# Conditioned transformer layer: gated unit, block attention, seven-product feed-forward

A Trainium2 kernel in Tile, and a series of changes to it. Each change is traced through the code, then its result is given.

The kernel first walks four quarters of 512 rows: it forms the modulated input as hi/lo float32r pairs in the `hbuf` slots, stores them to `h_d`, and multiplies them with the gated-unit weights on the tensor engine. The attention half reads the pairs back through `a_steps`, adds a bias table loaded from `bs_d`, and mixes its output with the gated unit's. The feed-forward part forms seven products over 2×2 splits, staged through `ht_d`, `ac_d` and `wdg_d`, and sums them into the `y` tiles before the last normalisation. The large float32 products are built from matmuls over hi and lo parts, three of them in `mm3`. The `Ring` objects only choose which slice is used next; the order between a writer and a reader of the same bytes comes from dependencies that the scheduler traces in code order.

## The inputs

The reference program's inputs, by name, type and shape:

~~~text
x: float32 [1, 2048, 1024]
c: float32 [1, 1024]
rel_bias: float32 [32, 8]
w_ada: float32 [1, 1024, 6144]
b_ada: float32 [1, 6144]
w_in: float32 [1, 1024, 1792]
b_in: float32 [1, 1792]
attn_sinks: float32 [1, 8]
gmlp_ln_g: float32 [1, 512]
gmlp_ln_b: float32 [1, 512]
gmlp_w_s: float32 [1, 8, 128, 128]
gmlp_b_s: float32 [1, 8, 128]
attn_out_g: float32 [1, 512]
gmlp_out_g: float32 [1, 512]
w_out: float32 [1, 1024, 1024]
ln1_g: float32 [1, 1024]
ln1_b: float32 [1, 1024]
w_gate_up: float32 [1, 1024, 5632]
w_down: float32 [1, 2816, 1024]
ln2_g: float32 [1, 1024]
ln2_b: float32 [1, 1024]
~~~

## The kernel

This version passes the check below. Parts that the changes do not touch are left out, as marked.

~~~python
import math
from contextlib import ExitStack
import concourse.bass as bass
import concourse.tile as tile
from concourse import mybir
from concourse.masks import make_identity
from concourse._compat import with_exitstack
F32 = mybir.dt.float32
F32R = mybir.dt.float32r
U32 = mybir.dt.uint32
AF = mybir.ActivationFunctionType
ALU = mybir.AluOpType
AX = mybir.AxisListType
P = 128
S = 2048
D = 1024
KC = 8
NQ = 4
TQ = 512
NT = 16
NF = 22
WB = 255
ALPHA = 2.0 ** 0.25
EPS = 1e-5
NEG = -1e30
class Ring:
    def __init__(self, items):
        self.items = list(items)
        self.i = 0
    def __call__(self):
        t = self.items[self.i % len(self.items)]
        self.i += 1
        return t
class Arena:
    def __init__(self, first):
        self.parts = [(0, first)]
    def extend(self, at, t):
        self.parts.append((at, t))
    def __getitem__(self, key):
        p, c = key
        at, t = [x for x in self.parts if x[0] <= c.start][-1]
        assert c.stop - at <= t.shape[1]
        return t[p, c.start - at:c.stop - at]
@with_exitstack
def tile_layer(ctx, tc, xT, x, cT, wada_ss, wada4, bada_p, bada_g, win_g, win_a,
               bin_p, bin_g, sinks, rel, onehot, lng, lnb, wsT, tri, bsT, wout, outg,
               ln1g, ln1b, wgu, wd, ln2g, ln2b, out):
    nc = tc.nc
    V, A, G, T, SY = nc.vector, nc.scalar, nc.gpsimd, nc.tensor, nc.sync
    statics = ctx.enter_context(tc.tile_pool(name="statics", bufs=1))
    smalls = ctx.enter_context(tc.tile_pool(name="smalls", bufs=4))
    psp = ctx.enter_context(tc.tile_pool(name="psp", bufs=1, space=bass.MemoryType.PSUM))
    dram = ctx.enter_context(tc.tile_pool(name="dram", bufs=1, space=bass.MemoryType.DRAM))
    NR = 37376
    NA = 20480
    NS = 24576
    NFP = 8704
    NF0 = 4096
    F = Arena(statics.tile([P, NF0], F32, name="F"))
    right = {}
    def right_tiles(name, *sizes):
        if "pool" in right:
            right["pool"].__exit__(None, None, None)
        right["pool"] = tc.tile_pool(name=name, bufs=1, side="right", reuse_waits="tile")
        pool = right["pool"].__enter__()
        return [pool.tile([P, n], dt, name=f"{name}{i}") for i, (n, dt) in enumerate(sizes)]
    F.extend(NF0, right_tiles("fa", (NFP - NF0, F32))[0])
    RAW = statics.tile([P, 4096], F32, name="RAW")
    G1B = statics.tile([P, D], F32, name="G1B")
    G2B = statics.tile([P, D], F32, name="G2B")
    ident = statics.tile([P, P], F32, name="ident")
    ones = statics.tile([P, P], F32, name="ones")
    CS = statics.tile([P, 192], F32, name="CS")
    PS = [psp.tile([P, 512], F32, name=f"PS{i}") for i in range(8)]
    gm_d = dram.tile([S, 512], F32, name="gm_d")
    at_d = dram.tile([NT, P, 512], F32, name="at_d")
    x1_d = dram.tile([S, D], F32, name="x1_d")
    ht_d = dram.tile([2, 7, P, 4, 512], F32, name="ht_d")
    ac_d = dram.tile([7, 8, P, 11 * P], F32, name="ac_d")
    wdg_d = dram.tile([NF, P, D], F32, name="wdg_d")
    bs_d = dram.tile([8, P * WB], F32, name="bs_d")
    h_d = dram.tile([NQ, KC, P, 1024], F32, name="h_d")
    raw = Ring([RAW[:, i * 1024:(i + 1) * 1024] for i in range(4)])
    def small(n, tag):
        return smalls.tile([P, n], F32, tag=tag, name=tag)
    cpos = [0]
    def const(n):
        r = CS[:, cpos[0]:cpos[0] + n]
        cpos[0] += n
        return r
    make_identity(nc, ident)
    V.memset(ones, 1.0)
    c_in, c_s = const(8), const(8)
    bap = const(32)
    mod = const(32)
    ssqa, ssqg, ra, rg, rt = const(16), const(16), const(16), const(16), const(16)
    expo = const(8)
    SY.dma_start(c_in, cT)
    A.activation(c_s, c_in, AF.Silu)
    V.memset(expo[:, 0:4], -0.5)
    V.memset(expo[:, 4:8], 0.5)
    CS2 = statics.tile([P, 32], F32, name="CS2")
    R = Arena(statics.tile([P, NA], F32R, name="R"))
    mid_pool = tc.tile_pool(name="mid", bufs=1)
    R.extend(NA, mid_pool.__enter__().tile([P, NS - NA], F32R, name="R1"))
    bs2 = CS2[:, 0:8]
    sink, nsink = CS2[:, 8:16], const(8)
    bqk = CS2[:, 16:22]
    og = CS2[:, 22:30]
    def split_hi(hi, src, eng=None, **kw):
        (eng or A).activation(hi, src, AF.Copy, **kw)
    def split_lo(lo, src, hi, eng=None):
        (eng or V).tensor_tensor(lo, src, hi.bitcast(F32), op=ALU.subtract)
    def mm3(ps, lh, ll, rh, rl, start, stop, **kw):
        T.matmul(ps, lh, rh, start=start, stop=False, **kw)
        T.matmul(ps, lh, rl, start=False, stop=False, **kw)
        T.matmul(ps, ll, rh, start=False, stop=stop, **kw)
    f0 = 0
    def fal(n):
        nonlocal f0
        r = F[:, f0:f0 + n]
        f0 += n
        assert f0 <= NFP, f0
        return r
    ur = Ring([fal(2048)])
    bgb = fal(1024)
    lngb = fal(512)
    lnbb = fal(512)
    sqr = Ring([fal(512) for _ in range(3)])
    early = fal(6 * 512)
    xgr = Ring([early[:, i * 512:(i + 1) * 512] for i in range(5)])
    gsq = early[:, 2560:3072]
    accs = Ring([z[:, i * 256:(i + 1) * 256] for z in (lngb, lnbb, early[:, 2048:2560]) for i in range(2)])
    wgv = [(R[:, k * 512:(k + 1) * 512], R[:, 4096 + k * 512:4096 + (k + 1) * 512]) for k in range(KC)]
    wgu_ = [(R[:, 8192 + k * 512:8192 + (k + 1) * 512], R[:, 12288 + k * 512:12288 + (k + 1) * 512])
            for k in range(KC)]
    def hslot(k):
        o = 16384 + k * 1024
        return R[:, o:o + 512], R[:, o + 512:o + 1024], R[:, o:o + 1024]
    hbuf = [hslot(k) for k in range(8)]
    sc1, sh1, sc2, sh2 = mod[:, 0:8], mod[:, 8:16], mod[:, 16:24], mod[:, 24:32]
    RS = [RAW[:, i * 1024:(i + 1) * 1024] for i in range(4)]
    rx_ = Ring(RS[0:2])
    rw_ = Ring(RS[2:4])
    def load(r, src):
        SY.dma_start(r, src)
        return r
    def load_x(q, pr, r=None):
        return load(rx_() if r is None else r, xT[q, pr])
    def make_h(q, hT, k, r, first=False):
        h = r[:, (k % 2) * 512:(k % 2) * 512 + 512]
        if first:
            V.tensor_scalar(h, h, sc1[:, k:k + 1], sh1[:, k:k + 1], op0=ALU.mult, op1=ALU.add)
        else:
            A.activation(h, h, AF.Identity, bias=sh1[:, k:k + 1], scale=sc1[:, k:k + 1])
        hi, lo, both = hT[k]
        split_hi(hi, h)
        split_lo(lo, h, hi)
        SY.dma_start(h_d[q, k], both.bitcast(F32))
    def load_wg(j, dst, pr, eng, r):
        r = load(r, win_g[j * 4 + pr])
        for i in range(2):
            hi, lo = dst[2 * pr + i]
            src = r[:, i * 512:(i + 1) * 512]
            split_hi(hi, src)
            split_lo(lo, src, hi, eng)
    def ada_ss(k):
        av = accs()
        ps = PS[7][:, 0:2]
        if k == 0:
            SY.dma_start(bap, bada_p)
            V.tensor_scalar(bap[:, 0:8], bap[:, 0:8], 1.0, None, op0=ALU.add)
            V.tensor_scalar(bap[:, 16:24], bap[:, 16:24], 1.0, None, op0=ALU.add)
        ru = load(ra0(), wada_ss[k, 1])
        r = load(ra0(), wada_ss[k, 0])
        for rc in range(4):
            w = r[:, rc * 256:(rc + 1) * 256]
            if rc == 0:
                V.tensor_scalar(av, w, c_s[:, 0:1], None, op0=ALU.mult)
            else:
                V.scalar_tensor_tensor(av, w, c_s[:, rc:rc + 1], av, op0=ALU.mult, op1=ALU.add)
        for j in range(2):
            for rc in range(4):
                T.matmul(ps[:, j:j + 1], ru[:, rc * 256 + j * 128:rc * 256 + (j + 1) * 128],
                         c_s[:, 4 + rc:5 + rc], start=rc == 0, stop=False)
            T.matmul(ps[:, j:j + 1], av[:, j * 128:(j + 1) * 128], ones[:, 0:1], start=False, stop=True)
        V.tensor_tensor(mod.rearrange("p (j k) -> p k j", j=4)[:, k, 0:2], ps,
                        bap.rearrange("p (j k) -> p k j", j=4)[:, k, 0:2], op=ALU.add)
    def gelu(o, ps, bias):
        xg = xgr()
        V.tensor_tensor(xg, ps, bias, op=ALU.add)
        o = xg if o is None else o
        A.activation(o, xg, AF.Gelu_apprx_tanh)
        return o
    def gv_post(ps, t):
        v = gelu(None, ps, bgb[:, 0:512])
        v3 = v.rearrange("p (g c) -> p g c", g=8)
        s1, s2, rs = small(8, "s1"), small(8, "s2"), small(8, "rs")
        V.tensor_reduce(s1, v3, axis=AX.X, op=ALU.add)
        V.tensor_scalar(s1, s1, 1.0 / 64.0, None, op0=ALU.mult)
        G.tensor_tensor(v3, v3, s1[:, :, None].to_broadcast([P, 8, 64]), op=ALU.subtract)
        sq = sqr()
        A.activation(sq, v, AF.Square)
        V.tensor_reduce(s2, sq.rearrange("p (g c) -> p g c", g=8), axis=AX.X, op=ALU.add)
        V.tensor_scalar(s2, s2, 1.0 / 64.0, EPS, op0=ALU.mult, op1=ALU.add)
        G.tensor_tensor(rs, s2, expo[:, 0:1].to_broadcast([P, 8]), op=ALU.pow)
        G.tensor_tensor(v3, v3, rs[:, :, None].to_broadcast([P, 8, 64]), op=ALU.mult)
        G.tensor_tensor(v, v, lngb, op=ALU.mult)
        V.tensor_tensor(v, v, lnbb, op=ALU.add)
        hi, lo = vn[0][:, t * 512:(t + 1) * 512], vn[1][:, t * 512:(t + 1) * 512]
        split_hi(hi, v)
        split_lo(lo, v, hi)
    dense = Ring(PS[0:6])
    gate = Ring(PS[6:8])
    def proj(ps, hT, t, k, w):
        hi, lo, _ = hT[k]
        mm3(ps, hi[:, t * 128:(t + 1) * 128], lo[:, t * 128:(t + 1) * 128], w[k][0], w[k][1],
            k == 0, k == KC - 1)
    def gating(q, u):
        u3 = u.rearrange("p (t c) -> p t c", t=4)
        vh = vn[0].rearrange("p (t c) -> p t c", t=4)
        vl = vn[1].rearrange("p (t c) -> p t c", t=4)
        for gp in range(0, 8, 2):
            ps = gate()
            for j in range(2):
                g = gp + j
                ps3 = ps[:, j * 256:(j + 1) * 256].rearrange("p (t c) -> p t c", t=4)
                cs = slice(g * 64, (g + 1) * 64)
                gs = slice(g * 128, (g + 1) * 128)
                mm3(ps3, wsh[:, gs], wsl[:, gs], vh[:, :, cs], vl[:, :, cs], True, True)
            for j in range(2):
                g = gp + j
                ps3 = ps[:, j * 256:(j + 1) * 256].rearrange("p (t c) -> p t c", t=4)
                cs = slice(g * 64, (g + 1) * 64)
                V.scalar_tensor_tensor(u3[:, :, cs], ps3, bs2[:, g:g + 1], u3[:, :, cs],
                                       op0=ALU.add, op1=ALU.mult)
        for t in range(4):
            A.activation(gsq, u3[:, t, :], AF.Square, accum_out=ssqg[:, q * 4 + t:q * 4 + t + 1])
        SY.dma_start(gm_d[q * 512:(q + 1) * 512, :].rearrange("(t p) c -> p t c", p=P), u3)
    u = ur()
    start_pool = tc.tile_pool(name="start", bufs=1)
    st_ = start_pool.__enter__().tile([P, NR - NS], F32, name="st")
    fr = [st_[:, o:o + 1024] for o in range(0, 12288, 1024)]
    ra0 = Ring(RS + [G1B, G2B, bgb] + fr[10:12])
    xr0 = Ring(fr[6:10])
    wr0 = Ring(fr[2:6])
    gr0 = Ring(fr[0:2])
    tiles0 = [dense() for _ in range(6)]
    hT = hbuf[0:8]
    rx0 = {}
    def prep0(k):
        ada_ss(k)
        if k % 2 == 0:
            rx0[k // 2] = load_x(0, k // 2, xr0())
        make_h(0, hT, k, rx0[k // 2], True)
        if k % 2 == 0:
            load_wg(0, wgv, k // 2, V, wr0())
            load_wg(1, wgu_, k // 2, V, gr0())
    prep0(0)
    relx, ohx = sqr.items[0][0:32, 0:8], sqr.items[0][0:32, 256:512]
    bstage = [ur.items[0][:, h * 256:h * 256 + WB] for h in range(8)]
    SY.dma_start(relx, rel)
    SY.dma_start(ohx[:, 0:WB], onehot)
    for h in range(8):
        ps = PS[6][:, 0:WB]
        T.matmul(ps, relx[:, h:h + 1].to_broadcast([32, P]), ohx[:, 0:WB], start=True, stop=True)
        A.activation(bstage[h], ps, AF.Copy, scale=8.0)
    for k in range(KC):
        if k + 1 < KC:
            prep0(k + 1)
        for t in range(6):
            proj(tiles0[t], hT, t % 4, k, wgv if t < 4 else wgu_)
    for h in range(8):
        SY.dma_start(bs_d[h].rearrange("(p w) -> p w", w=WB), bstage[h])
    start_pool.__exit__(None, None, None)
    late_pool = tc.tile_pool(name="late", bufs=1)
    R.extend(NS, late_pool.__enter__().tile([P, NR - NS], F32R, name="R2"))
    hbuf += [hslot(k) for k in range(8, 14)]
    hring = Ring(hbuf[8:] + hbuf[:8])
    vn = (R[:, 30720:32768], R[:, 32768:34816])
    wsh, wsl = R[:, 34816:35840], R[:, 35840:36864]
    SY.dma_start(bgb, bin_g.to_broadcast([P, 1024]))
    SY.dma_start(lngb, lng.to_broadcast([P, 512]))
    SY.dma_start(lnbb, lnb.to_broadcast([P, 512]))
    SY.dma_start(bs2, bsT)
    SY.dma_start(sink, sinks.to_broadcast([P, 8]))
    V.tensor_scalar(nsink, sink, -1.0, None, op0=ALU.mult)
    SY.dma_start(bqk, bin_p)
    SY.dma_start(og, outg)
    r = rw_()
    SY.dma_start(r, wsT)
    r2 = rw_()
    SY.dma_start(r2[:, 0:128], tri)
    V.tensor_scalar(r2[:, 0:128], r2[:, 0:128], 2.0, None, op0=ALU.mult)
    r3 = r.rearrange("p (g t) -> p g t", g=8)
    G.tensor_tensor(r3, r3, r2[:, None, 0:128].to_broadcast([P, 8, 128]), op=ALU.mult)
    split_hi(wsh, r)
    split_lo(wsl, r, wsh, G)
    ahT = [hbuf[(k + 4) % 8] for k in range(KC)]
    woff = [0, 2048, 4096, 6144, 8192, 10240]
    wa = [(R[:, o:o + 1024], R[:, o + 1024:o + 2048]) for o in woff]
    def load_wa(i):
        r = rw_()
        SY.dma_start(r, win_a[i])
        hi, lo = wa[i]
        split_hi(hi, r)
        split_lo(lo, r, hi, G if i % 2 else V)
    def h_steps(q, hT):
        rr_ = {}
        def step(k):
            if k == 0:
                rr_[0] = load_x(q, 0)
                rr_[1] = load_x(q, 1)
            make_h(q, hT, k, rr_[k // 2])
            if k % 2 == 1 and k // 2 + 2 < 4:
                rr_[k // 2 + 2] = load_x(q, k // 2 + 2)
        return step
    def a_steps(q):
        return lambda k: SY.dma_start(ahT[k][2].bitcast(F32), h_d[q, k])
    def ada_piece(v, rc, dst):
        r = rw_()
        SY.dma_start(r, wada4[v, rc])
        if rc == 0:
            V.tensor_scalar(dst, r, c_s[:, 0:1], None, op0=ALU.mult)
        else:
            V.scalar_tensor_tensor(dst, r, c_s[:, rc:rc + 1], dst, op0=ALU.mult, op1=ALU.add)
    def ada_bcast(acc, j, bank):
        r = rw_()
        SY.dma_start(r, bada_g[j:j + 1, :].to_broadcast([P, D]))
        for h in range(2):
            ps = bank()
            T.matmul(ps, ones, acc[:, h * 512:(h + 1) * 512], start=True, stop=True)
            V.tensor_tensor(acc[:, h * 512:(h + 1) * 512], ps, r[:, h * 512:(h + 1) * 512], op=ALU.add)
    def ada_part(acc, dst, bias, bank):
        ps = bank()
        for k in range(KC):
            T.matmul(ps[:, k:k + 1], acc[:, k * 128:(k + 1) * 128], ones[:, 0:1], start=True, stop=True)
        V.tensor_tensor(dst, ps[:, 0:8], bias, op=ALU.add)
    ada_list = [(v, rc) for v in range(3) for rc in range(8)]
    def ada_next():
        if not ada_list:
            return
        v, rc = ada_list.pop(0)
        dst = G2B if v else G1B
        ada_piece(v, rc, dst)
        if rc == 7:
            if v == 0:
                ada_bcast(G1B, 0, banks[0])
            else:
                ada_part(G2B, (None, sc2, sh2)[v], bap[:, 8 + 8 * v:16 + 8 * v], banks[0])
    banks = [gate]
    pend = None
    for q in range(NQ):
        nhT = [hring() for _ in range(KC)] if q < NQ - 1 else ahT
        nstep = h_steps(q + 1, nhT) if q < NQ - 1 else a_steps(0)
        nfree = 6 if q < NQ - 1 else 4
        if q > 0:
            u = ur()
        order = [4, 5, 0, 1, 2, 3, 6, 7] if q == 0 else range(8)
        for n_, i in enumerate(order):
            t = i % 4
            w = wgv if i < 4 else wgu_
            if n_ < nfree:
                nstep(n_)
            if q == 0 and i < 6:
                ps = tiles0[i]
            else:
                ps = dense()
                for k in range(KC):
                    proj(ps, hT, t, k, w)
                    if i == 7 and q < NQ - 1 and k < 2:
                        nstep(6 + k)
                    if i == 7 and q == NQ - 1 and k >= 4:
                        nstep(k)
            if i == 0 and pend is not None:
                gating(*pend)
            if i < 4:
                gv_post(ps, t)
            else:
                gelu(u[:, t * 512:(t + 1) * 512], ps, bgb[:, 512:1024])
            if q == NQ - 1 and i >= 4:
                load_wa(i - 4)
        pend = (q, u)
        hT = nhT
    pend1 = pend
    f0 = 0
# ... lines 387 to 414 left out
    VB = 33664
    vring = Ring([[R[:, o:o + 192] for o in (VB + i * 384, VB + i * 384 + 192, VB + 768, VB + 960)]
                  for i in range(2)])
    def two(t):
        return t.rearrange("p (j c) -> p j c", j=3)[:, 0:3:2, :]
    halves = (slice(0, 64), slice(64, 128))
    def evac_k(q, ps):
        c = slice((1 + 4 * (q % 2)) * 128, (5 + 4 * (q % 2)) * 128)
        for kv in range(2):
            src, b = ps[halves[kv], :], bqk[halves[kv], 0:1]
            A.activation(khh[kv][halves[kv], c], src, AF.Identity, bias=b)
            A.activation(khh[kv][halves[1 - kv], c], src, AF.Identity, bias=b)
            V.scalar_tensor_tensor(klo[kv][halves[kv], c], src, b, khh[kv][halves[kv], c].bitcast(F32),
                                   op0=ALU.add, op1=ALU.subtract)
        if q > 0 and q % 2 == 0:
            for t in khh + klo:
                V.tensor_copy(t[:, 0:128], t[:, 1024:1152].bitcast(F32))
    def evac_q(qs, g, ps):
        for kv in range(2):
            src, b = ps[halves[kv], :], bqk[halves[kv], 2 + g:3 + g]
            dst = qs[kv * 4 + g]
            A.activation(dst[halves[kv], :], src, AF.Identity, bias=b)
            V.scalar_tensor_tensor(dst[halves[1 - kv], :], src, b, dst[halves[kv], :].bitcast(F32),
                                   op0=ALU.add, op1=ALU.subtract)
# ... lines 439 to 511 left out
    def unit_av(q, bl, kv, st, p3):
# ... lines 513 to 527 left out
        return ph, pl, oh, ol
    def unit_av2(q, bl, kv, av):
        blk = q * 4 + bl
        ph, pl, oh, ol = av
# ... lines 532 to 535 left out
        for i, (lh, rh) in enumerate(ms):
            T.matmul(psav, lh, rh, start=(kv == 0 and i == 0), stop=(kv == 1 and i == len(ms) - 1))
        if kv == 0:
            return
        o = outr()
        A.activation(o, psav, AF.Copy)
        sq = sqa()
        A.activation(sq, psav, AF.Square)
# ... lines 544 to 547 left out
    def unit_ss(blk, ss):
        tp = trr()
        T.matmul(tp[:, 0:1], ss, ones[:, 0:1], start=True, stop=True)
        V.tensor_copy(ssqa[:, blk:blk + 1], tp[:, 0:1])
        if blk % 4 == 3:
            c4 = slice(blk - 3, blk + 1)
            V.tensor_scalar(ssqa[:, c4], ssqa[:, c4], 1.0 / 512.0, EPS, op0=ALU.mult, op1=ALU.add)
            V.tensor_scalar(ssqg[:, c4], ssqg[:, c4], 1.0 / 512.0, EPS, op0=ALU.mult, op1=ALU.add)
            G.tensor_tensor(ra[:, c4], ssqa[:, c4], expo[:, 0:4], op=ALU.pow)
            G.tensor_tensor(rt[:, c4], ssqa[:, c4], expo[:, 4:8], op=ALU.pow)
            G.tensor_tensor(rg[:, c4], ssqg[:, c4], expo[:, 0:4], op=ALU.pow)
            V.tensor_tensor(rg[:, c4], rg[:, c4], rt[:, c4], op=ALU.mult)
# ... lines 560 to 562 left out
    def load_wo(k):
        r = raw()
        SY.dma_start(r, wout[k])
        G.tensor_tensor(r, r, G1B, op=ALU.mult)
        split_hi(wo[k][0], r, scale=og[:, k:k + 1])
        V.scalar_tensor_tensor(wo[k][1], r, og[:, k:k + 1], wo[k][0].bitcast(F32),
                               op0=ALU.mult, op1=ALU.subtract)
    def mix_load(t):
        r, xr = raw(), raw()
        SY.dma_start(r[:, 0:512], at_d[t])
        SY.dma_start(r[:, 512:1024], gm_d[t * P:(t + 1) * P, :])
        SY.dma_start(xr, x[t * P:(t + 1) * P, :])
        return r, xr
    def mix_prep(t, r, xr):
        A.activation(xr, xr, AF.Copy, scale=ALPHA)
        G.tensor_scalar(r[:, 512:1024], r[:, 512:1024], rg[:, t:t + 1], 0.0, op0=ALU.mult, op1=ALU.add)
        mh, ml = mxr()
        split_hi(mh[:, 0:512], r[:, 0:512])
        split_lo(ml[:, 0:512], r[:, 0:512], mh[:, 0:512], G)
        return mh, ml
    def mix_tr(r, mx):
        mh, ml = mx
        tp = trr()
        for j in range(4):
            T.transpose(tp[:, j * 128:(j + 1) * 128], r[:, 512 + j * 128:512 + (j + 1) * 128], ident)
        split_hi(mh[:, 512:1024], tp)
        split_lo(ml[:, 512:1024], tp, mh[:, 512:1024])
    def wo_steps(t, xr, mx, res, after=None):
        steps = []
        mh, ml = mx
        for h in range(2):
            cell = {}
            def one(k, h=h, cell=cell):
                if k == 0:
                    cell["ps"] = dense()
                ps = cell["ps"]
                hs = slice(h * 512, (h + 1) * 512)
                ks = slice(k * 128, (k + 1) * 128)
                mm3(ps, mh[:, ks], ml[:, ks], wo[k][0][:, hs], wo[k][1][:, hs], k == 0, k == KC - 1)
                if k == KC - 1:
                    V.scalar_tensor_tensor(res[:, hs], ps, ra[:, t:t + 1], xr[:, hs], op0=ALU.mult, op1=ALU.add)
                    if h == 1 and after is not None:
                        after()
            steps += [lambda k=k, one=one: one(k) for k in range(KC)]
        return steps
    st = (qsets(), vstr())
    nst = a_steps(1)
    for i, s_ in enumerate(aproj_steps(0, st, (2, 3, 1, 0, 4, 5))):
        s_()
        if i == 10:
            gating(*pend1)
        if i % 8 == 7 and i < 16:
            load_wa(4 + i // 8)
        if i % 6 == 5 and i >= 12:
            ada_next()
        if i == 15:
            G.memset(R[:, VB:VB + 1152].bitcast(F32), 0.0)
            V.memset(never, NEG)
            for kv in range(2):
                G.memset(klo[kv][halves[1 - kv], :].bitcast(F32), 0.0)
            G.memset(vdf, 1.0)
            G.affine_select(vdf, vdf, pattern=[[1, P]], compare_op=ALU.is_gt, fill=0.0,
                            base=0, channel_multiplier=-1)
            V.tensor_copy(pick.bitcast(U32), vdf)
            for h in range(8):
                SY.dma_start(bt3[:, h, :],
                             bs_d[h, 127:127 + 128 * (WB - 1)].rearrange("(p w) -> p w", w=WB - 1)[:, 0:128])
    for k in range(KC):
        nst(k)
    waiting = []
    queue_ss = []
    pending_wo = []
    NPRE = 4
    WPU = 10
    wo_at = [(2, 5), (2, 5), (2, 6), (2, 6)] + [(2, 7)] * 4
    mix_at = [(2, 7), (3, 1), (3, 3), (3, 5)]
    def attend(between):
        q_, bl_, kv_, st_, p_ = waiting.pop(0)
        av = unit_av(q_, bl_, kv_, st_, p_)
        between()
        done = unit_av2(q_, bl_, kv_, av)
        for a_ in queue_ss:
            unit_ss(*a_)
        queue_ss[:] = [done] if done else []
    for q in range(NQ):
        steps = []
# ... lines 649 to 654 left out
        for i in range(8):
            def products(i=i, q=q, steps=steps):
                if q < NQ - 1:
                    for s_ in steps[i * 7:(i + 1) * 7]:
                        s_()
                else:
                    for s_ in pending_wo[:WPU]:
                        s_()
                    del pending_wo[:WPU]
# ... lines 664 to 668 left out
            ada_next()
            if nst is not None and i == 6:
                for k in range(KC):
                    nst(k)
            for k in range(KC):
                if wo_at[k] == (q, i):
                    load_wo(k)
# ... lines 676 to 685 left out
        def products():
            for s_ in pending_wo[:WPU]:
                s_()
            del pending_wo[:WPU]
# ... lines 690 to 695 left out
    ffn_pool = tc.tile_pool(name="ffn", bufs=1, reuse_waits="tile")
    ffn = ffn_pool.__enter__()
    XF = ffn.tile([P, 2560], F32, name="XF")
    HA = ffn.tile([P, 10240], F32R, name="HA")
# ... lines 700 to 704 left out
    htb = fal(1024)
    dense = Ring(PS[0:4])
    trr = Ring(PS[4:8])
    sc2a = const(8)
    V.tensor_scalar(sc2a, sc2, 1.0 / ALPHA, None, op0=ALU.mult)
    HO = [(HA[:, 0:2048], HA[:, 2048:4096]), (HA[:, 4096:6144], HA[:, 6144:8192]),
# ... lines 711 to 714 left out
    def tile_of(half, m):
        hf, mm = divmod(m, 4)
        return (mm + 4 * half) if hf == 0 else 8 + 2 * mm + half
    def load_h(hf, i, ring=hraw):
        hi, lo = HO[i]
        for h in range(2):
            r = ring()
            SY.dma_start(r.rearrange("p (j c) -> p j c", j=2), ht_d[hf, i][:, 2 * h:2 * h + 2, :])
            hs = slice(h * 1024, (h + 1) * 1024)
            split_hi(hi[:, hs], r)
            split_lo(lo[:, hs], r, hi[:, hs])
    def ln_stats(r):
        st, mv, rs = small(12, "st"), small(2, "mv"), small(1, "rstd")
        for h in range(2):
            V.bn_stats(st[:, h * 6:(h + 1) * 6], r[:, h * 512:(h + 1) * 512])
        V.bn_aggr(mv, st)
        V.tensor_scalar(rs, mv[:, 1:2], EPS, None, op0=ALU.add)
        G.tensor_tensor(rs, rs, expo[:, 0:1], op=ALU.pow)
        return mv, rs
    def ln1(t, res):
        mv, rs = ln_stats(res)
        V.scalar_tensor_tensor(res, res, mv[:, 0:1], l1g, op0=ALU.subtract, op1=ALU.mult)
        V.scalar_tensor_tensor(res, res, rs, l1b, op0=ALU.mult, op1=ALU.add)
        SY.dma_start(x1_d[t * P:(t + 1) * P, :], res)
    def to_h2(res, h2):
        for h in range(2):
            tp = trr()
            for j in range(4):
                T.transpose(tp[:, j * 128:(j + 1) * 128], res[:, (h * 4 + j) * 128:(h * 4 + j + 1) * 128], ident)
            for j in range(4):
                k = h * 4 + j
                A.activation(h2[:, k * 128:(k + 1) * 128], tp[:, j * 128:(j + 1) * 128], AF.Identity,
                             bias=sh2[:, k:k + 1], scale=sc2a[:, k:k + 1])
    def h_pair(m):
        hf, mm = divmod(m, 4)
        def put(i, t):
            SY.dma_start(ht_d[hf, i][:, :, mm * 128:(mm + 1) * 128], t.rearrange("p (j c) -> p j c", j=4))
# ... lines 752 to 766 left out
    def h_tiles(ready):
        for t, res in sorted(ready, key=lambda r: place[r[0]]):
            half, m = place[t]
            to_h2(res, htb if half else hta)
            done.add(t)
            if half:
                assert tile_of(0, m) in done
                h_pair(m)
# ... lines 775 to 781 left out
    def stage_a(t):
        r, xr = mix_load(t)
        mx = mix_prep(t, r, xr)
        loads[t] = (r, xr, mx)
# ... lines 786 to 834 left out
    NIT = 22
    def wraw(u, it, f, h):
        if it < NIT:
            SY.dma_start(u.rearrange("p (g c) -> p g c", g=2),
                         wgu[2 * (it % 11) + f][:, :, h * 512:(h + 1) * 512].rearrange("g p c -> p g c"))
    def tt(o, a, b, op):
        V.tensor_tensor(o, a, b, op=op)
# ... lines 842 to 860 left out
    def put_act(k, blk, it):
        hf, pr = divmod(it, 11)
        SY.dma_start(ac_d[k, hf * 4:(hf + 1) * 4, :, pr * 128:(pr + 1) * 128].rearrange("m p c -> p m c"),
                     blk.rearrange("p (m c) -> p m c", m=4))
    def act_of(dst, sg, pg, su, pu):
        tt(sg, sg, pg, ALU.add)
        A.activation(sg, sg, AF.Silu)
        tt(su, su, pu, ALU.add)
        tt(dst, sg, su, ALU.mult)
    def post(n):
        it, i = divmod(n, 7)
        c11, c22, c21, c12, p0, p2, p4, p5, p6 = acb
        if i == 0:
            A.activation(sxg, Xg, AF.Copy)
            A.activation(sxu, Xu, AF.Copy)
        elif i == 1:
            act_of(c11, sxg, Pg, sxu, Pu)
            put_act(1, c11, it)
        elif i == 2:
            A.activation(su2g, Xg, AF.Copy)
            A.activation(su2u, Xu, AF.Copy)
        elif i == 4:
            A.activation(su3g, Xg, AF.Copy)
            A.activation(su3u, Xu, AF.Copy)
            act_of(c22, su3g, Qg, su3u, Qu)
            put_act(3, c22, it)
# ... lines 887 to 901 left out
    def fold_wd(i, c):
        r = XF[:, 0:1024]
        if i == 1:
            tc.keep_in_program_order(SY.dma_start(r, wd[c]))
        if i == 4:
            tc.keep_in_program_order(V.tensor_tensor(r, r, G2B, op=ALU.mult))
            SY.dma_start(wdg_d[c], r)
    wraw(R11, 0, 0, 0)
# ... lines 910 to 916 left out
    for n in range(NIT * 7):
        it, i = divmod(n, 7)
        if n + 2 < NIT * 7:
            prep(n + 2)
        hi, lo = asl[n % 3]
        hh, hl = HO[i]
        for g in range(2):
            for j in range(4):
                ws = slice(g * 512 + j * 128, g * 512 + (j + 1) * 128)
                hs = slice(j * 512, (j + 1) * 512)
                mm3(banks4[i][g], hi[:, ws], lo[:, ws], hh[:, hs], hl[:, hs],
                    first[i] and j == 0, j == 3, skip_group_check=not first[i])
        if n == 0:
            trr = Ring(PS[6:8])
            h_tiles(last_h2)
        post(n)
        if it == 10:
            load_h(1, i)
        fold_wd(i, it)
    ffn_pool.__exit__(None, None, None)
    mid_pool.__exit__(None, None, None)
    yp = ctx.enter_context(tc.tile_pool(name="yp", bufs=1, reuse_waits="tile"))
    y = [[yp.tile([P, D], F32, name=f"y{half}_{m}") for m in range(8)] for half in range(2)]
    arw = Ring([F[:, i * 1408:(i + 1) * 1408] for i in range(2)])
    at_ = Ring([(R[:, o:o + 1408], R[:, o + 1408:o + 2816]) for o in (15104, 12288)])
    rw8 = [RAW[:, i * 512:(i + 1) * 512] for i in range(8)]
    rw2 = [F[:, 2816 + i * 512:3328 + i * 512] for i in range(2)]
    brw0, brw = Ring(rw8 + rw2), Ring(rw8[0:4] + rw2)
    held = rw8[4:8]
    BX = right_tiles("fx", (4096, F32R))[0]
    NB = 18
    bsl = [(t[:, o:o + 512], t[:, o + 512:o + 1024])
           for t, o in [(R, o) for o in [18432, 19456] + [k * 1024 for k in range(12)]]
           + [(BX, k * 1024) for k in range(4)]]
    bop = [((0, 0), ALU.add, (1, 1)), ((0, 1), ALU.subtract, (1, 1)), ((0, 0), None, None),
           ((1, 0), ALU.subtract, (0, 0)), ((0, 0), ALU.add, (0, 1)), ((1, 1), None, None),
           ((1, 0), ALU.add, (1, 1))]
    to = [[(0, 0, 1), (1, 1, 1)], [(0, 1, 1), (1, 1, 1)], [(1, 0, 1), (1, 1, -1)], [(0, 0, 1), (1, 0, 1)],
          [(1, 1, 1)], [(0, 0, -1), (0, 1, 1)], [(0, 0, 1)]]
    dn = Ring(PS)
    lg, lb = G1B, G2B
    seq = (2, 0, 1, 3, 4, 5, 6)
    def slot(n, c):
        return bsl[(11 * n + c) % NB]
    def bsum(n, c, into=None):
        b1, op, b2 = bop[seq[n]]
        def one(b, r):
            SY.dma_start(r, wdg_d[2 * c + b[0]][:, b[1] * 512:(b[1] + 1) * 512])
            return r
        new = brw if n else brw0
        into = new() if into is None else into
        one(b1, into)
        if b2 is not None:
            tt(into, into, one(b2, new()), op)
        return into
    def bsplit(n, c, r):
        hi, lo = slot(n, c)
        split_hi(hi, r)
        split_lo(lo, r, hi)
    def aprep(p, m):
        r = arw()
        SY.dma_start(r, ac_d[p, m])
        hi, lo = at_()
        split_hi(hi, r)
        split_lo(lo, r, hi)
        return hi, lo
    def final(half, m, tail):
        tg = tile_of(half, m)
        yt = y[half][m]
        mv, rs = ln_stats(yt)
        if tail:
            for h in range(2):
                hs = slice(h * 512, (h + 1) * 512)
                V.scalar_tensor_tensor(yt[:, hs], yt[:, hs], mv[:, 0:1], lg[:, hs],
                                       op0=ALU.subtract, op1=ALU.mult)
            for h in range(2):
                hs = slice(h * 512, (h + 1) * 512)
                V.scalar_tensor_tensor(yt[:, hs], yt[:, hs], rs, lb[:, hs], op0=ALU.mult, op1=ALU.add)
                SY.dma_start(out[tg * P:(tg + 1) * P, hs], yt[:, hs])
            return
        nm = small(1, "nmr")
        V.scalar_tensor_tensor(nm, mv[:, 0:1], -1.0, rs, op0=ALU.mult, op1=ALU.mult)
        A.activation(yt, yt, AF.Identity, bias=nm, scale=rs)
        V.tensor_tensor(yt, yt, lg, op=ALU.mult)
        G.tensor_tensor(yt, yt, lb, op=ALU.add)
        SY.dma_start(out[tg * P:(tg + 1) * P, :], yt)
    def y_load(half, m):
        tg = tile_of(half, m)
        tc.keep_in_program_order(SY.dma_start(y[half][m], x1_d[tg * P:(tg + 1) * P, :]))
    nxt = aprep(seq[0], 0)
    for c in range(11):
        bsplit(0, c, bsum(0, c))
    y_load(1, 0)
    SY.dma_start(lg, ln2g.to_broadcast([P, D]))
    SY.dma_start(lb, ln2b.to_broadcast([P, D]))
    for n, p in enumerate(seq):
        sums = []
        for m in range(8):
            ah, al = nxt
            if m < 7:
                nxt = aprep(p, m + 1)
            elif n < 6:
                nxt = aprep(seq[n + 1], 0)
            if n == 0:
                y_load(*((1, m + 1) if m < 7 else (0, 0)))
            if n == 1 and m < 7:
                y_load(0, m + 1)
            if n < 6:
# ... lines 1025 to 1029 left out
            for c in range(11):
                cs = slice(c * 128, (c + 1) * 128)
                bh, bl = slot(n, c)
                mm3(ps, ah[:, cs], al[:, cs], bh, bl, c == 0, c == 10)
                if n < 6 and m == 7 and c < 4:
                    bsplit(n + 1, 7 + c, sums[c])
            for half, h, sign in to[p]:
                ys = y[half][m][:, h * 512:(h + 1) * 512]
                V.tensor_tensor(ys, ys, ps, op=ALU.add if sign > 0 else ALU.subtract)
            if p == 4:
                final(1, m, False)
            if p == 6:
                final(0, m, m >= 6)
    right.pop("pool").__exit__(None, None, None)
def _bucket_rows():
    import numpy as np
    oh = np.zeros((32, WB), np.float32)
    for m in range(WB):
        d = (127 - m) % 128
        b = d if d < 16 else min(16 + int(math.log(d / 16.0) / math.log(8.0) * 16.0), 31)
        oh[b, m] = 1.0
    return oh
def _layout(inp):
    import numpy as np
    a = {k: np.asarray(v) for k, v in inp.items()}
    x = a["x"][0]
    w_ada = a["w_ada"][0].reshape(8, P, 6, 8, P)
# ... lines 1057 to 1066 left out
    o["cT"] = a["c"][0].reshape(8, P).T
    o["wada_ss"] = w_ada[:, :, [1, 0]].reshape(2, 4, P, 2, 8, P).transpose(4, 0, 2, 1, 3, 5).reshape(8, 2, P, 1024)
    o["wada4"] = w_ada[:, :, [2, 4, 3, 5]].transpose(2, 0, 1, 3, 4).reshape(4, 8, P, 1024)
    o["bada_p"] = b_ada[[1, 0, 4, 3]].transpose(2, 0, 1).reshape(P, 32)
# ... lines 1071 to 1094 left out
def kernel(**inputs):
# ... lines 1096 to 1102 left out
    for name, a in _layout(inputs).items():
        arrays[f"in_{name}_dram"] = a
        args[name] = nc.dram_tensor(f"in_{name}_dram", a.shape, _mybir.dt.from_np(a.dtype), kind="ExternalInput").ap()
    args["out"] = nc.dram_tensor("out_0_dram", (S, D), F32, kind="ExternalOutput").ap()
# ... lines 1107 to 1111 left out
~~~

## The check

Each version is built for the chip and then run in the instruction-level simulator with its race detector on. The run must end, and the outputs must be finite and agree with the reference within bounds. A version can fail by a data race (a PSUM bank conflict among them), a semaphore race, a deadlock, NaN or inf, wrong values, a read of memory that it has not written, or a refusal by the build. The simulator fills memory that was never written with NaN and refuses most reads of bytes that still belong to an earlier tile. Tile gives a tile its slot at its first write; tiles of one tag take their slots in the order in which the code first writes them, while other ready work may be reordered; a deadlock over slots is found when the kernel is built.

## Change 1, to the kernel above

~~~diff
--- before.py
+++ after.py
@@ -279,18 +279,18 @@
     hring = Ring(hbuf[8:] + hbuf[:8])
     vn = (R[:, 30720:32768], R[:, 32768:34816])
     wsh, wsl = R[:, 34816:35840], R[:, 35840:36864]
-    SY.dma_start(bgb, bin_g.to_broadcast([P, 1024]))
-    SY.dma_start(lngb, lng.to_broadcast([P, 512]))
-    SY.dma_start(lnbb, lnb.to_broadcast([P, 512]))
-    SY.dma_start(bs2, bsT)
-    SY.dma_start(sink, sinks.to_broadcast([P, 8]))
+    tc.keep_in_program_order(SY.dma_start(bgb, bin_g.to_broadcast([P, 1024])))
+    tc.keep_in_program_order(SY.dma_start(lngb, lng.to_broadcast([P, 512])))
+    tc.keep_in_program_order(SY.dma_start(lnbb, lnb.to_broadcast([P, 512])))
+    tc.keep_in_program_order(SY.dma_start(bs2, bsT))
+    tc.keep_in_program_order(SY.dma_start(sink, sinks.to_broadcast([P, 8])))
     V.tensor_scalar(nsink, sink, -1.0, None, op0=ALU.mult)
-    SY.dma_start(bqk, bin_p)
-    SY.dma_start(og, outg)
+    tc.keep_in_program_order(SY.dma_start(bqk, bin_p))
+    tc.keep_in_program_order(SY.dma_start(og, outg))
     r = rw_()
-    SY.dma_start(r, wsT)
+    tc.keep_in_program_order(SY.dma_start(r, wsT))
     r2 = rw_()
-    SY.dma_start(r2[:, 0:128], tri)
+    tc.keep_in_program_order(SY.dma_start(r2[:, 0:128], tri))
     V.tensor_scalar(r2[:, 0:128], r2[:, 0:128], 2.0, None, op0=ALU.mult)
     r3 = r.rearrange("p (g t) -> p g t", g=8)
     G.tensor_tensor(r3, r3, r2[:, None, 0:128].to_broadcast([P, 8, 128]), op=ALU.mult)
~~~

The change wraps the nine constant and weight loads that follow the opening of `late_pool` in `tc.keep_in_program_order`. Two things are to be checked: whether every earlier user of `bgb`, `lngb` and `lnbb` as `ra0` or `accs` scratch can finish without waiting on a pinned load, and whether the loads into `r` and `r2` from `rw_` follow the last `ada_ss` reads of those `RAW` slices.

`ra0` has nine entries with `bgb` at index 6, and each `ada_ss` draws two. So `ada_ss(3)` takes `bgb` as `ru` and `ada_ss(7)` takes it as `r`. `accs` has six entries: the halves of `lngb` come back in `ada_ss(6)` and `ada_ss(7)`, and `lnbb` is last used in `ada_ss(3)`. These users need `wada_ss` loads, `c_s`, `ones` and `bap`, and nothing that the nine loads write. All of them stand above the pinned lines. Each pinned load therefore waits only on earlier lines, and keeping the loads in the order written adds no edge that points backwards, so no circle closes. Their targets are slices of `F` below column 4096, of `CS2` and of `RAW`, all in long-lived `statics` tiles.

`rw_` holds `RS[2]` and `RS[3]`, and its first two draws are this `r` and `r2`. Counting draws of `ra0` from 0, `RS[2]` is last taken at draw 11, by `ada_ss(5)`, and `RS[3]` at draw 12, by `ada_ss(6)`. Those reads are traced before the two loads, which carry a write-after-read dependency on them. The same bytes arrive after the same readers.

Verdict: it passes the check.

Result: the version passed the check.

## Change 2, on top of change 1

~~~diff
--- before.py
+++ after.py
@@ -79,6 +79,7 @@
     ac_d = dram.tile([7, 8, P, 11 * P], F32, name="ac_d")
     wdg_d = dram.tile([NF, P, D], F32, name="wdg_d")
     bs_d = dram.tile([8, P * WB], F32, name="bs_d")
+    br_d = dram.tile([8, WB], F32, name="br_d")
     h_d = dram.tile([NQ, KC, P, 1024], F32, name="h_d")
     raw = Ring([RAW[:, i * 1024:(i + 1) * 1024] for i in range(4)])
     def small(n, tag):
@@ -153,10 +154,13 @@
             V.tensor_scalar(h, h, sc1[:, k:k + 1], sh1[:, k:k + 1], op0=ALU.mult, op1=ALU.add)
         else:
             A.activation(h, h, AF.Identity, bias=sh1[:, k:k + 1], scale=sc1[:, k:k + 1])
-        hi, lo, both = hT[k]
+        hi, lo, _ = hT[k]
         split_hi(hi, h)
         split_lo(lo, h, hi)
-        SY.dma_start(h_d[q, k], both.bitcast(F32))
+        if not first:
+            store_h(q, hT, k)
+    def store_h(q, hT, k):
+        return SY.dma_start(h_d[q, k], hT[k][2].bitcast(F32))
     def load_wg(j, dst, pr, eng, r):
         r = load(r, win_g[j * 4 + pr])
         for i in range(2):
@@ -165,25 +169,25 @@
             split_hi(hi, src)
             split_lo(lo, src, hi, eng)
     def ada_ss(k):
-        av = accs()
+        nd = 6 if k else 0
         ps = PS[7][:, 0:2]
         if k == 0:
             SY.dma_start(bap, bada_p)
             V.tensor_scalar(bap[:, 0:8], bap[:, 0:8], 1.0, None, op0=ALU.add)
             V.tensor_scalar(bap[:, 16:24], bap[:, 16:24], 1.0, None, op0=ALU.add)
-        ru = load(ra0(), wada_ss[k, 1])
-        r = load(ra0(), wada_ss[k, 0])
-        for rc in range(4):
-            w = r[:, rc * 256:(rc + 1) * 256]
-            if rc == 0:
-                V.tensor_scalar(av, w, c_s[:, 0:1], None, op0=ALU.mult)
-            else:
-                V.scalar_tensor_tensor(av, w, c_s[:, rc:rc + 1], av, op0=ALU.mult, op1=ALU.add)
+        r = [load(ra0(), wada_ss[k, hf]) for hf in range(2)]
+        piece = [r[rc // 4][:, rc % 4 * 256:rc % 4 * 256 + 256] for rc in range(8)]
+        if nd:
+            av = accs()
+            V.tensor_scalar(av, piece[0], c_s[:, 0:1], None, op0=ALU.mult)
+            for rc in range(1, nd):
+                V.scalar_tensor_tensor(av, piece[rc], c_s[:, rc:rc + 1], av, op0=ALU.mult, op1=ALU.add)
         for j in range(2):
-            for rc in range(4):
-                T.matmul(ps[:, j:j + 1], ru[:, rc * 256 + j * 128:rc * 256 + (j + 1) * 128],
-                         c_s[:, 4 + rc:5 + rc], start=rc == 0, stop=False)
-            T.matmul(ps[:, j:j + 1], av[:, j * 128:(j + 1) * 128], ones[:, 0:1], start=False, stop=True)
+            js = slice(j * 128, (j + 1) * 128)
+            for rc in range(nd, 8):
+                T.matmul(ps[:, j:j + 1], piece[rc][:, js], c_s[:, rc:rc + 1], start=rc == nd, stop=rc == 7 and not nd)
+            if nd:
+                T.matmul(ps[:, j:j + 1], av[:, js], ones[:, 0:1], start=False, stop=True)
         V.tensor_tensor(mod.rearrange("p (j k) -> p k j", j=4)[:, k, 0:2], ps,
                         bap.rearrange("p (j k) -> p k j", j=4)[:, k, 0:2], op=ALU.add)
     def gelu(o, ps, bias):
@@ -256,22 +260,25 @@
         if k % 2 == 0:
             load_wg(0, wgv, k // 2, V, wr0())
             load_wg(1, wgu_, k // 2, V, gr0())
-    prep0(0)
     relx, ohx = sqr.items[0][0:32, 0:8], sqr.items[0][0:32, 256:512]
-    bstage = [ur.items[0][:, h * 256:h * 256 + WB] for h in range(8)]
+    bstage = sqr.items[1][0:8, 0:WB]
     SY.dma_start(relx, rel)
     SY.dma_start(ohx[:, 0:WB], onehot)
-    for h in range(8):
-        ps = PS[6][:, 0:WB]
-        T.matmul(ps, relx[:, h:h + 1].to_broadcast([32, P]), ohx[:, 0:WB], start=True, stop=True)
-        A.activation(bstage[h], ps, AF.Copy, scale=8.0)
+    warm = hbuf[7][2]
+    V.memset(warm[:, 0:640].bitcast(F32), 0.0)
+    for _ in range(12):
+        T.matmul(PS[6], warm[:, 0:128], warm[:, 128:640], start=True, stop=True)
+    prep0(0)
+    T.matmul(PS[7][0:8, 256:256 + WB], relx, ohx[:, 0:WB], start=True, stop=True)
+    A.activation(bstage, PS[7][0:8, 256:256 + WB], AF.Copy, scale=8.0)
+    for _ in range(8):
+        T.matmul(PS[6], wgv[0][0][:, 0:128], wgv[0][0], start=True, stop=True)
     for k in range(KC):
         if k + 1 < KC:
             prep0(k + 1)
         for t in range(6):
             proj(tiles0[t], hT, t % 4, k, wgv if t < 4 else wgu_)
-    for h in range(8):
-        SY.dma_start(bs_d[h].rearrange("(p w) -> p w", w=WB), bstage[h])
+    tc.keep_in_program_order(SY.dma_start(br_d, bstage))
     start_pool.__exit__(None, None, None)
     late_pool = tc.tile_pool(name="late", bufs=1)
     R.extend(NS, late_pool.__enter__().tile([P, NR - NS], F32R, name="R2"))
@@ -296,6 +303,8 @@
     G.tensor_tensor(r3, r3, r2[:, None, 0:128].to_broadcast([P, 8, 128]), op=ALU.mult)
     split_hi(wsh, r)
     split_lo(wsl, r, wsh, G)
+    for k in range(KC):
+        tc.keep_in_program_order(store_h(0, hT, k))
     ahT = [hbuf[(k + 4) % 8] for k in range(KC)]
     woff = [0, 2048, 4096, 6144, 8192, 10240]
     wa = [(R[:, o:o + 1024], R[:, o + 1024:o + 2048]) for o in woff]
@@ -624,6 +633,7 @@
             G.affine_select(vdf, vdf, pattern=[[1, P]], compare_op=ALU.is_gt, fill=0.0,
                             base=0, channel_multiplier=-1)
             V.tensor_copy(pick.bitcast(U32), vdf)
+            SY.dma_start(bs_d.rearrange("h (p w) -> h p w", w=WB), br_d[:, None, :].to_broadcast([8, P, WB]))
             for h in range(8):
                 SY.dma_start(bt3[:, h, :],
                              bs_d[h, 127:127 + 128 * (WB - 1)].rearrange("(p w) -> p w", w=WB - 1)[:, 0:128])
@@ -941,7 +951,7 @@
     at_ = Ring([(R[:, o:o + 1408], R[:, o + 1408:o + 2816]) for o in (15104, 12288)])
     rw8 = [RAW[:, i * 512:(i + 1) * 512] for i in range(8)]
     rw2 = [F[:, 2816 + i * 512:3328 + i * 512] for i in range(2)]
-    brw0, brw = Ring(rw8 + rw2), Ring(rw8[0:4] + rw2)
+    brw0, brw = Ring(rw8), Ring(rw8[0:4] + rw2)
     held = rw8[4:8]
     BX = right_tiles("fx", (4096, F32R))[0]
     NB = 18
~~~

The change defers the first quarter's `h_d` stores, builds the bias table through `br_d`, re-splits the sums in `ada_ss`, adds warm-up matmuls and shortens `brw0`. Two things are to be checked: whether each `store_h(0, hT, k)` reads its `hbuf` slot before `hring` lets it be overwritten, and whether `bs_d` holds the rows of `br_d` for all partitions before the `bt3` loads.

At the pinned loop `hT` is still `hbuf[0:8]`. `hring` begins with the six slots `hbuf[8:]`, so quarter 0 draws those and then `hbuf[0]` and `hbuf[1]`, which `nstep(6 + k)` writes in tile `i == 7`. `hbuf[2]` to `hbuf[7]` are drawn one pass later. All these writes are traced below the loop and wait for their store, and the `a_steps(0)` loads follow the stores. Every pinned DMA needs only earlier lines.

`relx` and `ohx` give 8 × 255 values, which reach `br_d` through `bstage`. One DMA then writes all 8 × 128 × 255 elements of `bs_d`, each once; the Trainium skill's page "DMA: Bandwidth & Descriptors" lets a source repeat. It is traced between the `br_d` store and the `bt3` loads, so both dependencies hold.

The bias matmul's `start=True` falls between the closed groups of `ada_ss(0)` and `ada_ss(1)` in `PS[7]`. With `nd` = 6, pieces 0 to 5 enter `av` and 6 and 7 go straight to PSUM; with `nd` = 0 all eight do. The warm-up matmuls read columns that `V.memset` or `load_wg` has already filled and write `PS[6]`, whose next printed user, `gating`, begins with `start=True`. `brw0`'s eight slots serve eleven draws, each split before its redraw.

Verdict: it passes the check.

Result: the version passed the check.

## Change 3, on top of change 2

~~~diff
--- before.py
+++ after.py
@@ -633,7 +633,6 @@
             G.affine_select(vdf, vdf, pattern=[[1, P]], compare_op=ALU.is_gt, fill=0.0,
                             base=0, channel_multiplier=-1)
             V.tensor_copy(pick.bitcast(U32), vdf)
-            SY.dma_start(bs_d.rearrange("h (p w) -> h p w", w=WB), br_d[:, None, :].to_broadcast([8, P, WB]))
             for h in range(8):
                 SY.dma_start(bt3[:, h, :],
                              bs_d[h, 127:127 + 128 * (WB - 1)].rearrange("(p w) -> p w", w=WB - 1)[:, 0:128])
@@ -951,7 +950,7 @@
     at_ = Ring([(R[:, o:o + 1408], R[:, o + 1408:o + 2816]) for o in (15104, 12288)])
     rw8 = [RAW[:, i * 512:(i + 1) * 512] for i in range(8)]
     rw2 = [F[:, 2816 + i * 512:3328 + i * 512] for i in range(2)]
-    brw0, brw = Ring(rw8), Ring(rw8[0:4] + rw2)
+    brw0, brw = Ring(rw8 + rw2), Ring(rw8[0:4] + rw2)
     held = rw8[4:8]
     BX = right_tiles("fx", (4096, F32R))[0]
     NB = 18
~~~

The change deletes the DMA that broadcasts `br_d` into `bs_d` and puts the two `rw2` slices of `F` back into `brw0`. Two things are to be checked: whether the `rw2` slices are free of other live data while `bsum` uses them in the first product, and whether `bs_d` is written before the `bt3` loads read it.

`rw2` is `F[:, 2816:3328]` and `F[:, 3328:3840]`, while `arw` covers `F[:, 0:2816]`, so the two rings share no column. In the first product `seq[0]` is 2 and `bop[2]` has no second block, so `bsum` draws once for each of eleven `c`. Draws 8 and 9 land in `rw2`, and `bsplit` is traced on each before the next draw. Earlier users of those columns are ordered by write-after-read. This place holds.

In the version it starts from, `bstage` is stored to `br_d`, not to `bs_d`. The deleted DMA was the only printed line that wrote `bs_d`. What remains is its `dram.tile` declaration and the reads `bs_d[h, 127:127 + 128 * (WB - 1)]`. `br_d` is written and never read.

At `i == 15` the first `bt3` load, for `h` = 0, has no writer to wait for. It takes 128 rows of 128 elements from a DRAM tile that was never written, so all 16384 are the simulator's NaN. The seven other heads read the same unwritten tile.

Verdict: it produces NaN or inf.

Result: the version produced NaN or inf.

~~~text
NonfiniteError: bs_d_91 has 16384 nan elements, 100%
~~~
